# A change to a kernel

A Trainium2 kernel in raw Bass. Each change is traced through the code before it is run; then its result is given, and at the end why.

## The inputs

From the reference program:

~~~python
D_MODEL = 2048
BATCH = 1
SEQ = 512
DEPTH = 1
DEC_BATCH = 8
DEC_SEQ = 4
PAST_LEN = 2048
PAGE_SIZE = 128
A_HEADS = 16
A_HEAD_DIM = 64
A_WIDTH = A_HEADS * A_HEAD_DIM
DECAY_RANK = 64
ICLR_RANK = 64
A_COLS = 4 * A_WIDTH + DECAY_RANK + ICLR_RANK
GN_EPS = 64e-5
B_HEADS = 16
B_KV_HEADS = 4
B_GROUP = B_HEADS // B_KV_HEADS
B_HEAD_DIM = 64
B_WIDTH = B_HEADS * B_HEAD_DIM
B_KV_WIDTH = B_KV_HEADS * B_HEAD_DIM
B_COLS = 2 * B_WIDTH + 6 * B_KV_WIDTH + 3 * B_HEADS
CMP_BLOCK = 32
CMP_STRIDE = 16
SEL_BLOCK = 64
N_SELECT = 16
N_LOCAL = 2
WINDOW = 512
Q_BLOCK = 128
SEL_Q_BLOCK = 16
FORCED_SCORE = 1e4
ATTN_SCALE = B_HEAD_DIM ** -0.5
IN_COLS = A_COLS + B_COLS + 2 * D_MODEL
RMS_EPS = 1e-6
NEG = -1e30
kernel_name = 'hybrid_rwkv7_nsa_step'
~~~

The reference program's inputs, by name, type and shape:

~~~text
x_prompt: float32 [1, 512, 2048]
x_sample: float32 [8, 4, 2048]
cache_cmp_kv: float32 [1, 160, 128, 2, 4, 64]
cache_sel_kv: float32 [1, 160, 128, 2, 4, 64]
cache_win_kv: float32 [1, 8, 512, 2, 4, 64]
state_rwkv: float32 [1, 8, 16, 64, 64]
state_shift: float32 [1, 8, 4224]
page_table: int32 [8, 16]
norm_in: float32 [1, 2048]
w_in: float32 [1, 2048, 11952]
mu_shift: float32 [1, 4224]
w0: float32 [1, 1024]
w_up: float32 [1, 64, 1024]
a0: float32 [1, 1024]
a_up: float32 [1, 64, 1024]
k_k: float32 [1, 1024]
k_a: float32 [1, 1024]
r_k: float32 [1, 16, 64]
gn_w: float32 [1, 1024]
gn_b: float32 [1, 1024]
cmp_pos_k: float32 [1, 32, 64]
cmp_pos_v: float32 [1, 32, 64]
w_cmp_k: float32 [1, 64, 64]
w_cmp_v: float32 [1, 64, 64]
w_pa: float32 [1, 1024, 2048]
w_pb: float32 [1, 1024, 2048]
w_o: float32 [1, 2048, 2048]
norm_out: float32 [2048]
~~~

## The kernel

This version passes the check below. Parts that the changes do not touch are left out, as marked.

~~~python
from contextlib import ExitStack
import numpy as np
import concourse.bass as bass
from concourse import mybir
F32 = mybir.dt.float32
F32R = mybir.dt.float32r
I32 = mybir.dt.int32
ALU = mybir.AluOpType
ACT = mybir.ActivationFunctionType
AX = mybir.AxisListType
P = 128
D_MODEL = 2048
KD = D_MODEL // P
SEQ, DEC_B, DEC_T = 512, 8, 4
NS = DEC_B * DEC_T
NT = SEQ + NS
HALF = NT // 2
# ... lines 18 to 36 left out
    def link(ins):
        count[0] += 1
        ins.then_inc(sem, 1)
        eng.wait_ge(sem, count[0])
        return ins
# ... lines 42 to 44 left out
    link.restart = restart
# ... lines 46 to 62 left out
PIECES = 8
# ... lines 64 to 85 left out
class Projection:
    def __init__(self, nc, A, T, acc):
        sem = nc.alloc_semaphore
        self.nc, self.A, self.T, self.acc = nc, A, T, acc
# ... lines 90 to 100 left out
    def high(self, act, h):
# ... lines 102 to 104 left out
        self.nc.scalar.activation(self.T.Wh[h % N_SPLIT][:, :, :], self.T.raw[h % N_RAW][:, :, :], ACT.Copy)\
# ... lines 106 to 112 left out
    def piece(self, pe, g):
        s, part = divmod(g, PIECES)
# ... lines 115 to 117 left out
        if part == 0 and s >= 2:
            pe.wait_ge(self.evac_done, s - 1)
        hi, lo, acc = T.Wh[h % N_SPLIT], T.Wl[h % N_SPLIT], self.acc[s % 2]
        for k in (2 * part, 2 * part + 1):
            if s == 0:
                pe.wait_ge(self.x_ready, k + 1)
            for m, (w, x) in enumerate(((hi, T.xh), (hi, T.xl), (lo, T.xh))):
                for c in range(2):
                    ins = self.nc.tensor.matmul(acc[:, c, 0:HALF], w[:, k % KH, :], x[:, k, c * HALF:(c + 1) * HALF],
# ... lines 127 to 129 left out
    def evacuate(self, act, s, dst, scale=1.0):
        act.wait_ge(self.half_done, 2 * s + 2)
        self.nc.scalar.activation(dst.rearrange("p (a n) -> p a n", a=2), self.acc[s % 2][:, :, 0:HALF],
                                  ACT.Copy, scale=scale).then_inc(self.evac_done, 1)
# ... lines 134 to 140 left out
LAST_TOKENS = slice(SEQ - 1, NT, 4)
# ... lines 142 to 189 left out
    n, done, out, held, holder, bank = {"act": 0, "dve": 0}, {}, {}, {}, {}, {}
# ... lines 191 to 197 left out
def rwkv(nc, A, T, block):
    place, done_at, out_at, held, bank_of = job_tables()
    with ExitStack() as ctx:
        sb = lambda name, shape: ctx.enter_context(nc.sbuf_tensor(name, shape, F32))
        sem = nc.alloc_semaphore
        bank = ctx.enter_context(nc.psum_tensor("rbank", [P, 4, 512], F32))
# ... lines 204 to 206 left out
        with ExitStack() as early:
            own = lambda name, shape: early.enter_context(nc.sbuf_tensor(name, shape, F32))
            xT = own("xT", [P, KD, NT])
            sq, rs = [own(f"sq{j}", [P, NT]) for j in range(2)], own("rs", [P, NT])
# ... lines 211 to 231 left out
        S, Sd, S_nat = [sb(f"S{j}", [P, P]) for j in range(2)], sb("Sd", [P, P]), sb("S_nat", [P, P])
# ... lines 233 to 241 left out
        squared, ssum, rs_ready, xT_ready = sem("squared"), sem("ssum"), sem("rs_ready"), sem("xT_ready")
# ... lines 243 to 246 left out
        par_ready, scaled, mixed, lora_ready, tanh_done = (
            sem("r_" + n) for n in ("par_ready", "scaled", "mixed", "lora_ready", "tanh_done"))
# ... lines 249 to 293 left out
        def _(pool):
# ... lines 295 to 303 left out
            def send_tail(i, p):
                taken(pool, (i, "tail"))
                of = lambda name, rows: A[name][rows, 0:4 * A_WIDTH].rearrange("a (f p c) -> a f p c", f=4, p=8)[:, :, p, :]
                pool.dma_start(of("p_shift", slice(0, 1)), tail[0:1, :, :]).then_inc(tail_sent, 16)
                pool.dma_start(of("s_shift", slice(0, DEC_B)), tail[1:N_LAST, :, :]).then_inc(tail_sent, 16)
# ... lines 309 to 348 left out
        def _(dve):
# ... lines 350 to 355 left out
            link(v.reciprocal(rs[:, :], rs[:, :]))
# ... lines 357 to 387 left out
            dve.wait_ge(scaled, 1)
            mix(lora_in, lora, lora_mu[:, 0:1], lora_shift).then_inc(lora_ready, 1)
            def mix_pieces(p):
                def one(f):
                    dve.wait_ge(scaled, 1 + 4 * p + f + 1)
# ... lines 393 to 395 left out
            def operand_pieces(i, p):
# ... lines 397 to 413 left out
                def inverse(q):
                    if q == 0:
                        dve.wait_ge(knorm_sqrt, p + 1)
                    link(v.reciprocal(rn[:, q * P:(q + 1) * P], rn[:, q * P:(q + 1) * P]))
# ... lines 418 to 442 left out
            def normal_pieces(i):
                def inverse(q):
                    if q == 0:
                        dve.wait_ge(std_ready, i)
                    cols = slice(q * P, (q + 1) * P)
                    link(v.reciprocal(osd[:, cols], osd[:, cols]))
                def scaled():
# ... lines 450 to 456 left out
                return [*[lambda q=q: inverse(q) for q in range(4)], scaled, shifted, gate_it]
            for i in range(8):
# ... lines 459 to 469 left out
                over = lambda t: t[:, None, :].to_broadcast([P, NCH, CH])
# ... lines 471 to 484 left out
                def g_quarter(q):
                    dve.wait_ge(pe_jobs, done_at[i, f"G{q}"])
                    src = bank[:, bank_of[i, f"G{q}"], :].rearrange("p (n c) -> p n c", c=P)
                    tt(G[:, q % 2, 4 * (q // 2):4 * (q // 2) + 4, :], src,
                       m_G[:, None, :].to_broadcast([P, 4, P]), ALU.mult).then_inc(ev_dve, 1)
# ... lines 490 to 525 left out
                for n in range(NCH):
# ... lines 527 to 541 left out
                    for h, hp in enumerate((slice(0, CH), slice(CH, P))):
# ... lines 543 to 561 left out
        def _(act):
            f = nc.scalar.activation
            two = lambda t: t[:, :].rearrange("p (a n) -> p a n", a=2)
            for k in range(KD):
# ... lines 566 to 569 left out
                f(sq[k % 2][:, :], xT[:, k, :], ACT.Square).then_inc(squared, 1)
            act.wait_ge(ssum, KD)
            act.wait_ge(eps_ready, 1)
            f(two(rs), acc[0][:, :, 0:HALF], ACT.Sqrt, bias=eps[:, 0:1], scale=1.0 / D_MODEL).then_inc(rs_ready, 1)
            W.high(act, 0)
            for k in range(KD):
                act.wait_ge(xT_ready, k + 1)
                f(xh[:, k, :], xT[:, k, :], ACT.Copy).then_inc(xh_ready, 1)
# ... lines 578 to 580 left out
            def evacuate(s):
# ... lines 582 to 596 left out
                W.evacuate(act, s, dst, scale=HD ** -0.5 if c in Q_CHUNKS else 1.0)
# ... lines 598 to 609 left out
            def out(i, name, dst, src=None, func=ACT.Copy, **kw):
# ... lines 611 to 613 left out
            def scale_shift(p, fld):
                if fld == 0:
                    act.wait_ge(W.evac_done, seq_of[24 + p] + 1)
                f(u4[:, fld, :], in4[:, fld, :], ACT.Identity, scale=par2[:, p, fld:fld + 1]).then_inc(scaled, 1)
# ... lines 618 to 621 left out
            def head_zw(i, p):
                act.wait_ge(mixed, 4 * p + 2)
                f(sqk[:, :], u4[:, K_, 0:SEQ], ACT.Square, scale=par[:, p, KK_K:KK_K + 1]).then_inc(sqk_ready, 1)
                b = bank_of[i, "zw"]
                out(i, "zw", two(sw), bank[:, b:b + 2, 0:HALF], ACT.Sigmoid, bias=par[:, p, W0:W0 + 1])
            def head_za(i, p):
                b = bank_of[i, "za"]
                out(i, "za", two(a), bank[:, b:b + 2, 0:HALF], ACT.Sigmoid, bias=par[:, p, A0:A0 + 1])
# ... lines 630 to 633 left out
            def head_exps(i, p):
                act.wait_ge(cum_ready, p + 1)
                act.wait_ge(pe_jobs, done_at[i, "knorm"])
                f(Ei[:, :], cum[:, :], ACT.Exp, scale=-DECAY_SCALE).then_inc(exps_ready, 1)
                f(E0[:, :], E0[:, :], ACT.Exp, scale=DECAY_SCALE).then_inc(exps_ready, 1)
                act.wait_ge(exps_ready, 3 * p + 1)
                f(E1[:, :], cum[:, :], ACT.Exp, scale=DECAY_SCALE).then_inc(exps_ready, 1)
# ... lines 641 to 649 left out
            f(lora[:, :], lora_in[:, :], ACT.Identity, scale=lora_omu[:, 0:1]).then_inc(scaled, 1)
# ... lines 651 to 665 left out
            def squared_rest(i):
                taken(act, (i, "mean"))
                f(osq[:, :], oc[:, :], ACT.Square).then_inc(sq_ready, 1)
# ... lines 669 to 677 left out
            for i in range(8):
# ... lines 679 to 720 left out
                for h, name in enumerate(("W2a", "W2b")):
                    last = f(UV[0:CH, 0, h * CH:(h + 1) * CH], bank[0:CH, bank_of[i, name], 0:CH], ACT.Copy, scale=-1.0)
# ... lines 723 to 743 left out
        def _(pe):
            mm = nc.tensor.matmul
            pe.wait_ge(ones_set, 1)
            for k in range(KD):
                pe.wait_ge(squared, k + 1)
                for h in range(2):
                    ins = mm(acc[0][:, h, 0:HALF], ones[:, :], sq[k % 2][:, h * HALF:(h + 1) * HALF],
# ... lines 751 to 768 left out
            def head(name, i, p):
                job(i, name)
                if name in ("zw", "za"):
                    if name == "zw":
                        pe.wait_ge(wup_in[p % 2], 16 * (p // 2 + 1))
                    rows = slice(0, HD) if name == "zw" else slice(HD, P)
                    for h in range(2):
                        ins = mm(bank[:, bank_of[i, name] + h, 0:HALF], wup[p % 2][rows, :],
                                 lora[rows, h * HALF:(h + 1) * HALF], start=True, stop=True)
# ... lines 778 to 789 left out
            H = (slice(0, CH), slice(CH, P))
# ... lines 791 to 932 left out
def rest(nc, A, T, block):
# ... lines 934 to 937 left out
    with ExitStack() as ctx:
        sb = lambda name, shape: ctx.enter_context(nc.sbuf_tensor(name, shape, F32))
        ps = lambda name, shape: ctx.enter_context(nc.psum_tensor(name, shape, F32))
        sem = nc.alloc_semaphore
# ... lines 942 to 1021 left out
        def _(act):
# ... lines 1023 to 1039 left out
            def copies(s):
                n = s - FIRST
                act.wait_ge(full_tp, n + 1)
                f(u_tail[:, n * P:(n + 1) * P], tps[0:NS, 0:P], ACT.Copy).then_inc(tail_ev, 1)
                if n >= 2:
                    act.wait_ge(tok_out[n % 2], 16 * 2 * (n // 2))
                f(u_tok[n % 2][:, :, :], tpf[n % 2][:, :, :], ACT.Copy).then_inc(full_ev, 1)
            def compressed(b):
                n = place_of[b]
                act.wait_ge(proj_mm, n + 1)
                if b == DEC_B:
                    N = SEQ // STRIDE
                    f(kp_k[:, :, :], ps_c[:, 0:2, 0:N], ACT.Copy)
                    f(kp_v[:, :, :], ps_c[0:N, 2:4, :], ACT.Copy).then_inc(kv_ready, 1)
# ... lines 1054 to 1056 left out
                else:
                    if n:
                        act.wait_ge(kv_sent, 32 * n)
                    f(kv[:, :, :], ps_c[:, :, :], ACT.Copy).then_inc(kv_ready, 1)
# ... lines 1061 to 1082 left out
        def _(dve):
# ... lines 1084 to 1089 left out
            def weighted(s, pos, src, dst):
# ... lines 1091 to 1108 left out
            def sample_step(b, s):
# ... lines 1110 to 1114 left out
                weighted(s, pos_s, X[b % 2][:, :, s, :], lambda half: C[half][:, :].rearrange("p (q x) -> p q x", q=N_PAGES))
# ... lines 1116 to 1123 left out
            def prompt_step(k, s):
# ... lines 1125 to 1128 left out
                weighted(s, pos_w[:, k], src, lambda half: C[half][:, 0:2 * N].rearrange("p (g n) -> p g n", g=2))
# ... lines 1130 to 1144 left out
        def _(pe):
# ... lines 1146 to 1160 left out
            def product(b):
# ... lines 1162 to 1173 left out
                else:
                    pe.wait_ge(pooled_ready, b + 1)
                    x, k, v = pooled[b % 2], slice(0, HD), slice(HD, P)
# ... lines 1177 to 1192 left out
def rwkv_samples(nc, A, ctx):
    sb = lambda name, shape: ctx.enter_context(nc.sbuf_tensor(name, shape, F32))
    sem = nc.alloc_semaphore
    X = sb("sx", [P, DEC_T, 6, HD])
    tab = sb("stab", [P, 5, HD])
    S, prod = (sb(n, [P, HD, HD]) for n in ("sS", "s_prod"))
    w, kraw, sq, kk, b, k2, rk, o, gate = (
        sb("s_" + n, [P, DEC_T, HD]) for n in ("w", "kraw", "sq", "kk", "b", "k2", "rk", "o", "gate"))
# ... lines 1201 to 1205 left out
    o_done, sent, state_in = sem("s_o_done"), sem("s_sent"), sem("s_state_in")
    last_dim = lambda t, i: t[:, i, None, :].to_broadcast([P, HD, HD])
    over_j = lambda t: t[:, :, None].to_broadcast([P, HD, HD])
    over_d = lambda t: t[:, :, None].to_broadcast([P, DEC_T, HD])
    over_t = lambda k: tab[:, None, k, :].to_broadcast([P, DEC_T, HD])
# ... lines 1211 to 1216 left out
    def store(eng):
        eng.wait_ge(stepped, 1)
        eng.dma_start(A["s_rwkv"], S[:, :, :]).then_inc(sent, 16)
        eng.wait_ge(o_done, 1)
        eng.dma_start(A["oS"].rearrange("h n d -> (h n d)").rearrange("(p n) -> p n", p=P),
                      o[:, :, :].rearrange("p t d -> p (t d)")).then_inc(sent, 16)
        eng.wait_ge(sent, 32)
    def act_before(act):
        f = nc.scalar.activation
        act.wait_ge(loaded, 32)
        f(w[:, :, :], sw, ACT.Exp, scale=DECAY_SCALE).then_inc(act_done, 1)
# ... lines 1228 to 1230 left out
    def act_after(act):
        act.wait_ge(var_in, 1)
        nc.scalar.activation(var[:, :], var[:, :], ACT.Sqrt, bias=eps[:, 0:1], scale=1.0 / HD).then_inc(act_done, 1)
    def pool_steps(pool, between):
# ... lines 1235 to 1239 left out
        def link(ins):
            chained(ins)
            between()
        def row_sums(out):
            n = HD // 2
            while n > 1:
                link(tt(prod[:, :, 0:n], prod[:, :, 0:n], prod[:, :, n:2 * n], ALU.add))
                n //= 2
            return tt(out, prod[:, :, 0], prod[:, :, 1], ALU.add)
        for t in range(DEC_T):
            link(tt(prod[:, :, :], S[:, :, :], last_dim(kk, t), ALU.mult))
# ... lines 1251 to 1254 left out
            link(tt(prod[:, :, :], over_j(v[:, t, :]), last_dim(k2, t), ALU.mult))
            link(tt(S[:, :, :], S[:, :, :], prod[:, :, :], ALU.add))
            link(tt(prod[:, :, :], over_j(sa), last_dim(b, t), ALU.mult))
            link(tt(S[:, :, :], S[:, :, :], prod[:, :, :], ALU.subtract))
            link(tt(prod[:, :, :], S[:, :, :], last_dim(X[:, t], 0), ALU.mult))
# ... lines 1260 to 1266 left out
    def dve_before(dve):
        link = same_engine(dve, chain)
# ... lines 1269 to 1271 left out
        link(tt(sq[:, :, :], kraw[:, :, :], kraw[:, :, :], ALU.mult))
        link(red(ss[:, :], sq[:, :, :]))
# ... lines 1274 to 1276 left out
        link(stt(out=k2[:, :, :], in0=k2[:, :, :], scalar=1.0, in1=k, op0=ALU.add, op1=ALU.mult))
        dve.wait_ge(act_done, 2)
        link(vv.reciprocal(ss[:, :], ss[:, :]))
# ... lines 1280 to 1292 left out
    def dve_after(dve):
        link = same_engine(dve, chain)
# ... lines 1295 to 1298 left out
        link(tt(sq[:, :, :], oc[:, :, :], oc[:, :, :], ALU.mult))
        red(var[:, :], sq[:, :, :]).then_inc(var_in, 1)
        dve.wait_ge(act_done, 4)
        link(vv.reciprocal(var[:, :], var[:, :]))
# ... lines 1303 to 1331 left out
    engine = {"C": "dve", "S0": "dve", "S1": "dve", "CT": "act", "T0": "act", "T1": "dve", "O": "dve"}
    place, done, out, bank, held = {}, {}, {}, {}, {}
# ... lines 1334 to 1342 left out
def attend_prompt(nc, A, T, block):
    place, done_at, out_at, bank_of, held = prompt_jobs()
    with ExitStack() as ctx:
        sb = lambda name, shape: ctx.enter_context(nc.sbuf_tensor(name, shape, F32))
        sem = nc.alloc_semaphore
        bank = ctx.enter_context(nc.psum_tensor("a_bank", [P, 4, 512], F32))
# ... lines 1349 to 1356 left out
        S, PT = ([sb(f"a_{n}{j}", [P, 2, SEQ]) for j in range(2)] for n in ("S", "PT"))
# ... lines 1358 to 1360 left out
        part, tiny = [sb(f"a_part{j}", [P, HD]) for j in range(2)], sb("a_tiny", [P, 1])
# ... lines 1362 to 1368 left out
        chain, sent, stored = sem("a_chain"), sem("a_sent"), [sem(f"a_stored{j}") for j in range(2)]
# ... lines 1370 to 1389 left out
        def _(sp):
# ... lines 1391 to 1419 left out
            for w in range(len(ROWS)):
                last = N_TILE * w + N_TILE - 1
                if w % REP == 0 and w:
# ... lines 1423 to 1425 left out
                    sp.dma_start(A["obN"][:, :, g * REP * HD:(g + 1) * REP * HD],
                                 out[g % 2][:, :, :, :].rearrange("p t r d -> p t (r d)")).then_inc(sent, 16)
# ... lines 1428 to 1432 left out
            sp.dma_start(A["obN"][:, :, 3 * REP * HD:], out[1][:, :, :, :].rearrange("p t r d -> p t (r d)")).then_inc(sent, 16)
            store_samples(sp)
            sp.wait_ge(sent, 16 * G_KV)
# ... lines 1436 to 1458 left out
        def _(act):
# ... lines 1460 to 1481 left out
            def exps(u):
                w, t = divmod(u, N_TILE)
                for k in range(2):
                    background(place[f"S{k}", u])
                    taken(act, (f"S{k}", u))
                    f(S[u % 2][:, k, 0:keys(t)], S[u % 2][:, k, 0:keys(t)], ACT.Exp, scale=-1.0,
                      bias=mx[:, u % 4, k:k + 1], accum_out=sums[:, u % 4, k:k + 1]).then_inc(exp_done, 1)
            def row_exps(w):
                background(place["C", w])
                taken(act, ("C", w))
                for t in range(N_TILE):
                    f(Sc[w % 2][:, t, :], Sc[w % 2][:, t, :], ACT.Exp, scale=-1.0, bias=cmx[:, w % 2, t:t + 1],
                      accum_out=csum[:, w % 2, t:t + 1]).then_inc(c_exp, 1)
                act.wait_ge(c_exp, N_TILE * (w + 1))
                f(csum[:, w % 2, :], csum[:, w % 2, :], ACT.Identity, bias=tiny[:, 0:1]).then_inc(csum_ready, 1)
            def row_turned(w):
                background(place["CT", w])
                act.wait_ge(pe_jobs, done_at["CT", w])
                f(PTc[w % 2][:, :, :], bank[:, bank_of["CT", w], 0:P].rearrange("p (t n) -> p t n", t=N_TILE), ACT.Copy)\
# ... lines 1501 to 1516 left out
            for u in range(NU):
# ... lines 1518 to 1524 left out
                f(PT[u % 2][:, 0, 0:keys(t)], bank[:, bank_of["T0", u], 0:keys(t)], ACT.Copy).then_inc(ev_act, 1)
                act.wait_ge(inv_ready, u + 1)
                act.wait_ge(cinv_ready, w + 1)
                f(coef[:, u % 4, 0:1], inv[:, u % 4, 1:2], ACT.Identity, scale=gates[:, t, 32 + w:33 + w])
                f(coef[:, u % 4, 1:2], cinv[:, w % 2, t:t + 1], ACT.Identity, scale=gates[:, t, w:w + 1])\
# ... lines 1530 to 1541 left out
        def _(dve):
            v = nc.vector
            link = same_engine(dve, chain)
            def maxes(u):
                w, t = divmod(u, N_TILE)
                for k in range(2):
                    job = (f"S{k}", u)
                    dve.wait_ge(pe_jobs, done_at[job])
                    v.tensor_tensor_reduce(
                        out=S[u % 2][:, k, 0:keys(t)], in0=bank[:, bank_of[job], 0:keys(t)],
                        in1=bias[w % 2][:, SEQ - keys(t):SEQ], scale=-1.0, scalar=3e38,
                        op0=ALU.add, op1=ALU.min, accum_out=mx[:, u % 4, k:k + 1]).then_inc(ev_dve, 1)
            def row_maxes(w):
                dve.wait_ge(pe_jobs, done_at["C", w])
                for t in range(N_TILE):
                    last = v.tensor_tensor_reduce(
                        out=Sc[w % 2][:, t, :], in0=bank[:, bank_of["C", w], t * N_CMP_PAD:(t + 1) * N_CMP_PAD],
                        in1=cbias[w % 2][:, t, :], scale=-1.0, scalar=LOWEST,
                        op0=ALU.add, op1=ALU.min, accum_out=cmx[:, w % 2, t:t + 1])
                last.then_inc(ev_dve, 1)
            def row_inverse(w):
                dve.wait_ge(csum_ready, w + 1)
                v.reciprocal(cinv[:, w % 2, :], csum[:, w % 2, :]).then_inc(cinv_ready, 1)
            def outs(u):
                w, t = divmod(u, N_TILE)
                g, r = ROWS[w]
                if w % REP == 0 and t == 0 and g >= 2:
                    dve.wait_ge(sent, 16 * (g - 1))
                dve.wait_ge(pe_jobs, done_at["O", u])
                o = lambda k: bank[:, bank_of["O", u], k * HD:(k + 1) * HD]
                link(v.tensor_scalar(part[u % 2][:, :], o(0), inv[:, u % 4, 0:1], gates[:, t, 16 + w:17 + w],
                                     ALU.mult, ALU.mult))
                dve.wait_ge(coef_ready, u + 1)
                link(v.scalar_tensor_tensor(out=part[u % 2][:, :], in0=o(1), scalar=coef[:, u % 4, 0:1],
                                            in1=part[u % 2][:, :], op0=ALU.mult, op1=ALU.add))
                v.scalar_tensor_tensor(out=out[g % 2][:, t, r, :], in0=o(2), scalar=coef[:, u % 4, 1:2],
                                       in1=part[u % 2][:, :], op0=ALU.mult, op1=ALU.add).then_inc(ev_dve, 1)
# ... lines 1579 to 1585 left out
            for u in range(NU):
# ... lines 1587 to 1592 left out
                v.reciprocal(inv[:, u % 4, :], sums[:, u % 4, :]).then_inc(inv_ready, 1)
# ... lines 1594 to 1605 left out
        def _(pe):
# ... lines 1607 to 1632 left out
            def score(u):
                w, t = divmod(u, N_TILE)
                banks = [job(f"S{k}", u) for k in range(2)]
                for k, rows in enumerate((slice(0, HD), slice(HD, P))):
                    done(mm(banks[k][:, 0:keys(t)], q[w % 2][rows, t * P:(t + 1) * P], kT[w // REP % 2][rows, 0:keys(t)],
                            start=True, stop=True))
            def turn(u):
# ... lines 1640 to 1663 left out
            for u in range(NU):
# ... lines 1665 to 1667 left out
                turn(u)
# ... lines 1669 to 1691 left out
    engine = {"sm": "dve", "ptc": "act", "imp": "act", "imp2": "dve", "W": "dve", "K0": "dve", "K1": "dve", "K2": "dve",
              "K3": "dve", "TW": "act", "T0": "dve", "T1": "act", "T2": "act", "T3": "act", "Tn": "act", "Pn": "dve"}
    turning = ("W", "K0", "K1", "K2", "K3", "TW", "Tn", "T0", "T1", "T2", "T3")
    place, done, out, bank, held, last = {}, {}, {}, {}, {}, {}
# ... lines 1696 to 1712 left out
def attend_samples(nc, A, T, block):
    order, place, done_at, out_at, bank_of, held = sample_jobs()
    W = T.W.stage(PROMPT_CHUNKS, N_CHUNK)
    with ExitStack() as ctx:
        sb = lambda name, shape: ctx.enter_context(nc.sbuf_tensor(name, shape, F32))
        sem = nc.alloc_semaphore
        bank = ctx.enter_context(nc.psum_tensor("d_bank", [P, 4, 512], F32))
# ... lines 1720 to 1724 left out
        bias, S = sb("d_bias", [P, S_END]), sb("d_S", [P, S_WNEW])
# ... lines 1726 to 1747 left out
        o_ready, sent, chain = sem("d_o_ready"), sem("d_sent"), sem("d_chain")
# ... lines 1749 to 1818 left out
        def _(act):
# ... lines 1820 to 1845 left out
            def out(job, dst, src):
                background(place[job])
                act.wait_ge(pe_jobs, done_at[job])
                f(dst, src, ACT.Copy).then_inc(ev_act, 1)
            def row_exp(bp):
                taken(act, ("sm", bp))
                f(Sc[:, :], Sc[:, :], ACT.Exp, scale=-1.0, bias=cmn[:, 0:1], accum_out=csum[:, 0:1]).then_inc(c_exp, 1)
# ... lines 1853 to 1862 left out
            def store(bp):
                act.wait_ge(o_ready, bp + 1)
                act.dma_start(A["obS"][bp], o[bp % 2][:, :]).then_inc(sent, 16)
# ... lines 1866 to 1880 left out
            for g2 in range(2):
                rows = slice(g2 * HD, (g2 + 1) * HD)
                for gp in range(2):
                    ins = f(q[rows, :, gp, g2 * 16:(g2 + 1) * 16].rearrange("p b (t r) -> p b t r", r=REP),
                            q_raw[rows, gp, :, :].rearrange("p r (b t) -> p b t r", t=DEC_T), ACT.Copy)
# ... lines 1886 to 1891 left out
            for bp in range(N_BP):
                background(place["W", bp])
                act.wait_ge(w_max, bp + 1)
                f(S[:, S_WIN:S_SEL], S[:, S_WIN:S_SEL], ACT.Exp, scale=-1.0, bias=wmn[:, 2:3], accum_out=sums[:, 5:6])
                f(Sn[bp % 2][:, 0, :], Sn[bp % 2][:, 0, :], ACT.Exp, scale=-1.0, bias=wmn[:, 2:3], accum_out=sums[:, 6:7])\
# ... lines 1897 to 1907 left out
                f(Sn[bp % 2][:, 1, :], Sn[bp % 2][:, 1, :], ACT.Exp, scale=-1.0, bias=smn[:, 0:1], accum_out=sums[:, 4:5])\
                    .then_inc(n_exp, 1)
                for n in range(4):
                    tile = S[:, S_SEL + 512 * n:S_SEL + 512 * (n + 1)]
                    f(tile, tile, ACT.Exp, scale=-1.0, bias=smn[:, 0:1], accum_out=sums[:, n:n + 1]).then_inc(s_exp, 1)
# ... lines 1913 to 1919 left out
            act.wait_ge(sent, 16 * N_BP)
# ... lines 1921 to 1924 left out
        def _(dve):
# ... lines 1926 to 1937 left out
            def lowest(out, a, b, into):
                return ttr(out=out, in0=a, in1=b, scale=-1.0, scalar=3e38, op0=ALU.add, op1=ALU.min, accum_out=into)
# ... lines 1940 to 1944 left out
            def normalize(bp):
                dve.wait_ge(c_exp, bp + 1)
                link(v.reciprocal(csum[:, :], csum[:, :]))
                ts(Sc[:, :], Sc[:, :], csum[:, 0:1], None, ALU.mult).then_inc(c_norm, 1)
            def select(bp):
# ... lines 1950 to 1953 left out
                si = score[:, None, :].to_broadcast([P, N_SEL, N_SEL])
                sj = score[:, :, None].to_broadcast([P, N_SEL, N_SEL])
# ... lines 1956 to 1967 left out
            link(tt(row_gates, bank[:, BANK_A, 0:4 * N_GATE].rearrange("p (x h) -> p x h", h=16),
                    own_head[:, None, :].to_broadcast([P, 12, 16]), ALU.mult))
# ... lines 1970 to 1976 left out
            for bp in range(N_BP):
# ... lines 1978 to 1989 left out
                lowest(tiles, tiles, mb[:, 0:N_SEL - 1, None].to_broadcast([P, N_SEL - 1, SEL_BLOCK]), smn[:, 0:1])
                link(lowest(Sn[bp % 2][:, 1, :], Sn[bp % 2][:, 1, :], mb[:, N_SEL - 1:N_SEL].to_broadcast([P, DEC_T]), smn[:, 1:2]))
# ... lines 1992 to 2002 left out
                link(v.reciprocal(den[:, :], den[:, :]))
# ... lines 2004 to 2011 left out
                if bp >= 2:
                    dve.wait_ge(sent, 16 * (bp - 1))
# ... lines 2014 to 2019 left out
        def _(pe):
# ... lines 2021 to 2026 left out
            rows = lambda b2, gp: slice(b2 * HD + gp * 32, b2 * HD + gp * 32 + 32)
# ... lines 2028 to 2051 left out
            def turn(b, bp, n):
# ... lines 2053 to 2096 left out
            for job in order:
# ... lines 2098 to 2115 left out
                elif name in ("TW", "T0", "T1", "T2", "T3"):
                    ins = turn(b, bp, ("TW", "T0", "T1", "T2", "T3").index(name))
# ... lines 2118 to 2128 left out
KW = A_WIDTH // P
N_OUT = D_MODEL // P
N_HALVES, N_RING_M = 6 * N_OUT, 4
def merge_and_out(nc, A):
    with ExitStack() as ctx:
        sb = lambda name, shape, dt=F32: ctx.enter_context(nc.sbuf_tensor(name, shape, dt))
        sem = nc.alloc_semaphore
# ... lines 2136 to 2139 left out
        prod = sb("m_prod", [P, 2, NT])
        xr, sq = (sb("m_" + n, [P, 2, NT]) for n in ("xr", "sq"))
        oa_s, ob_s = (t[0:NS, :, :].rearrange("p a n -> p (a n)")[:, 0:1024] for t in (xr, sq))
        ident, ones, g_out, eps = sb("m_ident", [P, P]), sb("m_ones", [P, P]), sb("m_g_out", [P, KD]), sb("m_eps", [P, 1])
        own = lambda stack, name, shape, dt: stack.enter_context(nc.sbuf_tensor(name, shape, dt))
        with ExitStack() as place:
            o_hi = own(place, "m_o_hi", [P, KD, NT], F32R)
            with ExitStack() as upper:
                buf = own(upper, "m_buf", [P, KD * NT], F32)
                o_raw = own(upper, "m_o_raw", [P, KD, NT], F32)
                gT = buf[:, 0:KW * NT].rearrange("p (k n) -> p k n", n=NT)
                ob_tok = buf[:, KW * NT:KW * NT + 4096].rearrange("p (t n) -> p t n", t=4)
                sg = o_raw[:, KW:KD, :]
            m_hi, m_lo = (own(place, "m_m_" + n, [P, KD, NT], F32R) for n in ("hi", "lo"))
        h = own(ctx, "m_h", [P, KD, NT], F32)
        acc = [ctx.enter_context(nc.psum_tensor(f"m_acc{j}", [P, 2, 512], F32)) for j in range(2)]
        turn = [ctx.enter_context(nc.psum_tensor(f"m_turn{j}", [P, 512], F32)) for j in range(2)]
        sum_sq = ctx.enter_context(nc.psum_tensor("m_sum_sq", [P, 2, 512], F32))
        oa_in, ob_in, g_in = ([sem(f"m_{n}{q}") for q in range(2)] for n in ("oa_in", "ob_in", "g_in"))
        oa_s_in, ob_s_in, ident_in, g_out_in = (sem("m_" + n) for n in ("oa_s_in", "ob_s_in", "ident_in", "g_out_in"))
        w_in, gates_in = ([sem(f"m_{n}{j}") for j in range(N_RING_M)] for n in ("w_in", "gates_in"))
        x_in = [sem(f"m_x_in{j}") for j in range(2)]
        w_hi_done, w_lo_done, half_done, gated = (sem("m_" + n) for n in ("w_hi_done", "w_lo_done", "half_done", "gated"))
        sig, silu, tps, taken, o_hi_done, o_lo_done = (
            sem("m_" + n) for n in ("sig", "silu", "tps", "taken", "o_hi_done", "o_lo_done"))
        multiplied, m_sum, m_hi_done, m_lo_done = (sem("m_" + n) for n in ("multiplied", "m_sum", "m_hi_done", "m_lo_done"))
# ... lines 2166 to 2171 stand in the diff
        SCALE_AT = 2 * N_OUT + 20
        first_half = lambda n: n if n < 2 * N_OUT else 2 * n - 2 * N_OUT
        last_half = lambda n: first_half(n + 1) - 1
        AHEAD = 2
        TURN_AT = 3
        def halves_of(n):
            first = 0 if n == 0 else first_half(n) + AHEAD
            return range(first, min(first_half(n + 1) + AHEAD, N_HALVES))
        def turns_of(n):
            return (2 * (n - TURN_AT), 2 * (n - TURN_AT) + 1) if 0 <= n - TURN_AT < 4 else ()
        @block.sync
        def _(sp):
            def weights(x):
                if x < 2 * N_OUT:
                    src = A["w_mo"][x % N_OUT][:, x // N_OUT * KW:(x // N_OUT + 1) * KW, :]
                else:
                    u, k = divmod(x - 2 * N_OUT, 2)
                    src = A["w_mo"][N_OUT + u % N_OUT][:, k * KW:(k + 1) * KW, :]
# ... lines 2190 to 2193 left out
            def residual(u):
                t, c = divmod(u, N_OUT)
                sp.dma_start(xr[:, u % 2, 0:HALF], A["xT"][:, c, t * HALF:(t + 1) * HALF]).then_inc(x_in[u % 2], 16)
# ... lines 2197 to 2205 left out
                sp.dma_start(ob_tok[:, :, 512 * q:512 * (q + 1)], A["obN"][:, :, 512 * q:512 * (q + 1)]).then_inc(ob_in[q], 16)
            for n in range(2, N_RING_M):
                merge_gates(n)
            residuals = [0]
            for x in range(N_RING_M, N_HALVES):
                sp.wait_ge(w_lo_done, x - N_RING_M + 1)
                weights(x)
                if x < 2 * N_OUT:
                    sp.wait_ge(multiplied, x - N_RING_M + 1)
                    merge_gates(x)
                elif x >= 2 * N_OUT + N_RING_M and x % 2 and residuals[0] < 2 * N_OUT:
                    c = residuals[0]
                    if c < 2:
                        sp.wait_ge(taken, 2 + KW)
                    else:
                        sp.wait_ge(added, c - 1)
                    residual(c)
                    residuals[0] += 1
# ... lines 2224 to 2229 stand in the diff
                src = A["obS"][b // 2, (b % 2) * HD:(b % 2 + 1) * HD, :].rearrange("(g t r) d -> t g (r d)", g=G_KV, t=DEC_T)
                pool.dma_start(ob_s[b * DEC_T:(b + 1) * DEC_T, :].rearrange("n (g x) -> n g x", g=G_KV), src)\
                    .then_inc(ob_s_in, 16)
            for q in range(2):
                rows = slice(COL_GB + 512 * q, COL_GB + 512 * (q + 1))
# ... lines 2235 to 2246 stand in the diff
            act.dma_start(oa_s[:, :].rearrange("n (h d) -> n h d", h=16), A["oS"].rearrange("h n d -> n h d"))\
                .then_inc(oa_s_in, 16)
            act.dma_start(ident[:, :], A["ident"]).then_inc(ident_in, 16)
            def high_part(x):
                act.wait_ge(w_in[x % N_RING_M], 16 * (x // N_RING_M + 1))
                if x >= N_RING_M:
                    act.wait_ge(half_done, x - N_RING_M + 1)
                f(w_hi[x % N_RING_M][:, :, :], w[x % N_RING_M][:, :, :], ACT.Copy).then_inc(w_hi_done, 1)
            def sigmoid(n):
                act.wait_ge(gates_in[n % N_RING_M], 16 * (n // N_RING_M + 1))
                f(gates[n % N_RING_M][:, :], gates[n % N_RING_M][:, :], ACT.Sigmoid).then_inc(gated, 1)
            def o_high(k):
                cols = slice(0, SEQ if k < KW else NT)
                f(o_hi[:, k, cols], o_raw[:, k, cols], ACT.Copy).then_inc(o_hi_done, 1)
            def square(u):
                t, c = divmod(u, N_OUT)
# ... lines 2263 to 2269 stand in the diff
                f(prod[:, 0, t * HALF:(t + 1) * HALF], sum_sq[:, t, 0:HALF], ACT.Sqrt, bias=eps[:, 0:1], scale=1.0 / D_MODEL)\
                    .then_inc(rooted, 1)
            for k in range(KW):
                if k % 4 == 0:
                    act.wait_ge(oa_in[k // 4], 16)
                if k in (0, 3, 5):
                    high_part((k + 1) // 2 - (k > 0))
                o_high(k)
            act.wait_ge(taken, 1)
            f(o_hi[:, 0:KW, SEQ:NT], o_raw[:, 0:KW, SEQ:NT], ACT.Copy).then_inc(o_hi_done, 1)
            for n in range(UNITS):
                for x in halves_of(n):
                    if n or x > 2:
                        high_part(x)
                if n < 2 * N_OUT:
                    sigmoid(n)
                if 1 <= n < 3:
                    q = n - 1
                    act.wait_ge(g_in[q], 16)
                    f(sg[:, 4 * q:4 * q + 4, :], gT[:, 4 * q:4 * q + 4, :], ACT.Sigmoid).then_inc(sig, 1)
                for c in turns_of(n):
                    act.wait_ge(taken, 2 + c + 1)
                    o_high(KW + c)
                if N_OUT < n <= 2 * N_OUT:
                    c = n - 1 - N_OUT
                    act.wait_ge(m_sum, c + 1)
                    f(m_hi[:, c, :], prod[:, c % 2, :], ACT.Copy).then_inc(m_hi_done, 1)
                if n > 2 * N_OUT:
                    square(n - 1 - 2 * N_OUT)
                if n == SCALE_AT - 1:
                    root(0)
            square(2 * N_OUT - 1)
            root(1)
        @block.vector
        def _(dve):
            v = nc.vector
            link = same_engine(dve, chain)
            link(v.memset(eps[:, :], RMS_EPS))
            def low_part(x):
                dve.wait_ge(w_hi_done, x + 1)
                if x >= N_RING_M:
                    dve.wait_ge(half_done, x - N_RING_M + 1)
                j = x % N_RING_M
                v.tensor_tensor(w_lo[j][:, :, :], w[j][:, :, :], w_hi[j][:, :, :].bitcast(F32), ALU.subtract)\
                    .then_inc(w_lo_done, 1)
            def o_low(k):
                dve.wait_ge(o_hi_done, k + 1 if k < KW else k + 2)
                cols = slice(0, SEQ if k < KW else NT)
                v.tensor_tensor(o_lo[:, k, cols], o_raw[:, k, cols], o_hi[:, k, cols].bitcast(F32), ALU.subtract)\
                    .then_inc(o_lo_done, 1)
            def silu_half(q):
                dve.wait_ge(sig, q + 1)
                half = slice(4 * q, 4 * q + 4)
                v.tensor_tensor(gT[:, half, :], gT[:, half, :], sg[:, half, :], ALU.mult).then_inc(silu, 1)
            def gate_product(n):
                dve.wait_ge(half_done, last_half(n) + 1)
                dve.wait_ge(gated, n + 1)
                dst = o_raw[:, n, :] if n < N_OUT else prod[:, n % 2, :]
                v.tensor_tensor(two(dst), acc[n % 2][:, :, 0:HALF], two(gates[n % N_RING_M][:, :]), ALU.mult).then_inc(multiplied, 1)
            def merged(n):
                c = n - N_OUT
                if c >= 2:
                    dve.wait_ge(m_lo_done, c - 1)
                gate_product(n)
                dve.wait_ge(multiplied, n + 1)
                v.tensor_tensor(prod[:, n % 2, :], prod[:, n % 2, :], o_raw[:, c, :], ALU.add).then_inc(m_sum, 1)
            def merged_low(c):
                dve.wait_ge(m_hi_done, c + 1)
                v.tensor_tensor(m_lo[:, c, :], prod[:, c % 2, :], m_hi[:, c, :].bitcast(F32), ALU.subtract).then_inc(m_lo_done, 1)
            def add_residual(n):
                u = n - 2 * N_OUT
                t, c = divmod(u, N_OUT)
                dve.wait_ge(half_done, last_half(n) + 1)
                dve.wait_ge(x_in[u % 2], 16 * (u // 2 + 1))
# ... lines 2344 to 2357 stand in the diff
                elif n < 2 * N_OUT:
                    merged(n)
                else:
                    add_residual(n)
            for k in range(KW):
                if k in (0, 3, 5):
                    low_part((k + 1) // 2 - (k > 0))
                o_low(k)
            dve.wait_ge(tps, 1)
            v.tensor_copy(o_raw[:, 0:KW, SEQ:NT], turn[0][:, 0:KW * NS].rearrange("p (k n) -> p k n", n=NS)).then_inc(taken, 1)
            dve.wait_ge(o_hi_done, KW + 1)
            v.tensor_tensor(o_lo[:, 0:KW, SEQ:NT], o_raw[:, 0:KW, SEQ:NT], o_hi[:, 0:KW, SEQ:NT].bitcast(F32), ALU.subtract)\
                .then_inc(o_lo_done, 1)
            for n in range(UNITS):
                for x in halves_of(n):
                    if n or x > 2:
                        low_part(x)
                if 1 <= n < 3:
                    silu_half(n - 1)
                if n == TURN_AT:
                    dve.wait_ge(silu, 2)
                    dve.wait_ge(tps, 2)
                    v.tensor_tensor(o_raw[:, KW:KD, SEQ:NT], turn[1][:, 0:KW * NS].rearrange("p (k n) -> p k n", n=NS),
                                    gT[:, :, SEQ:NT], ALU.mult).then_inc(taken, 1)
                for c in turns_of(n):
                    dve.wait_ge(tps, 2 + c + 1)
                    v.tensor_tensor(o_raw[:, KW + c, 0:SEQ], turn[c % 2][:, :], gT[:, c, 0:SEQ], ALU.mult).then_inc(taken, 1)
                if n:
                    finish(n - 1)
                for c in turns_of(n):
                    o_low(KW + c)
                if N_OUT + 2 <= n <= 2 * N_OUT:
                    merged_low(n - 2 - N_OUT)
# ... lines 2391 to 2405 stand in the diff
            def turn_samples(j, src):
                for c in range(KW):
                    ins = mm(turn[j][:, c * NS:(c + 1) * NS], src[:, c * P:(c + 1) * P], ident[0:NS, 0:NS], start=True, stop=True)
                ins.then_inc(tps, 1)
            def turn_prompt(c):
                pe.wait_ge(ob_in[c // 4], 16)
                pe.wait_ge(taken, 1 if c == 0 else 2 if c == 1 else c + 1)
                for t in range(4):
                    ins = nc.tensor.transpose(turn[c % 2][:, t * P:(t + 1) * P], ob_tok[:, t, c * P:(c + 1) * P], ident[:, :])
                ins.then_inc(tps, 1)
            def half(x, out, tiles, x_hi, x_lo, start, stop, ready, parts=(0, 1)):
                pe.wait_ge(w_lo_done, x + 1)
                j = x % N_RING_M
                for k in tiles:
                    if ready is not None:
                        pe.wait_ge(ready[0], k + 1 + ready[1])
                    for m, (a, b) in enumerate(((w_hi, x_hi), (w_hi, x_lo), (w_lo, x_hi))):
                        for c in parts:
                            ins = mm(out[:, c, 0:HALF], a[j][:, k % KW, :], b[:, k, c * HALF:(c + 1) * HALF],
                                     start=(start and k == tiles[0] and m == 0), stop=(stop and k == tiles[-1] and m == 2))
                ins.then_inc(half_done, 1)
            def square_sum(u):
                pe.wait_ge(squared, u + 1)
                t, c = divmod(u, N_OUT)
                mm(sum_sq[:, t, 0:HALF], ones[:, :], sq[:, u % 2, 0:HALF], start=(c == 0), stop=(c == N_OUT - 1))\
                    .then_inc(summed, 1)
            lower, upper = range(KW), range(KW, KD)
            def first_unit():
                pe.wait_ge(w_lo_done, 1)
                for c in range(2):
# ... lines 2436 to 2440 left out
                    for k in lower:
                        if c == 0:
                            pe.wait_ge(o_lo_done, k + 1)
                        for m, (a, b) in enumerate(((w_hi, o_hi), (w_hi, o_lo), (w_lo, o_hi))):
                            ins = mm(acc[0][:, c, 0:HALF], a[0][:, k, :], b[:, k, c * HALF:(c + 1) * HALF],
# ... lines 2446 to 2476 left out
        before = nc.snapshot_sems()
# ... lines 2478 to 2484 left out
def laid_out(i):
# ... lines 2486 to 2491 left out
    out = {
# ... lines 2493 to 2524 left out
        "g_out": per_channel(i["norm_out"][0] if i["norm_out"].ndim > 1 else i["norm_out"]),
# ... lines 2526 to 2581 left out
_OUTS = [
    ("yT", (P, KD, NT)),
# ... lines 2584 to 2595 left out
def kernel(**inputs):
# ... lines 2597 to 2601 left out
    A = {}
    for name, a in arrays.items():
        arrays[name] = a = np.ascontiguousarray(a)
        A[name] = nc.dram_tensor(f"in_{name}", a.shape, mybir.dt.from_np(a.dtype), kind="ExternalInput").ap()
    for name, shape in _OUTS:
        A[name] = nc.dram_tensor(f"out_{name}", shape, F32, kind="ExternalOutput").ap()
    for name, shape in _SCRATCH:
        A[name] = nc.dram_tensor(f"tmp_{name}", shape, F32, kind="Internal").ap()
# ... lines 2610 to 2613 left out
    y = out["yT"].transpose(2, 1, 0).reshape(NT, D_MODEL)
    out["y_prompt"], out["y_sample"] = y[:SEQ], y[SEQ:]
    return tuple(out[n].reshape(s) for n, s in zip(_RESULTS, _SHAPES))
~~~

## The check

Each version is built for the chip and then run in the instruction-level simulator with its race detector on. The run must end, and the outputs must be finite and agree with the reference within bounds. A version can fail by a data race, a semaphore race, a deadlock, NaN or inf, wrong values, a read of memory that it has not written, or a refusal by the build. The simulator fills memory that was never written with NaN and refuses most reads of bytes that still belong to an earlier tile. The race detector takes semaphore waits and drains, with what follows from them, as order. Queue order serves between TensorE's matmuls and transposes, except in the row-tile case below; on another engine it does not order a compute instruction's write after an earlier compute instruction's read, whatever the distance. It also counts as data races, when nothing orders them, two engines on one PSUM bank and 32-partition quadrant, reads included; two matmuls from different row tiles of one tiling mode into one bank and quadrant; and two Pool instructions in which different Q7 cores both read or both write the same 16 partitions, the cores being counted from each operand's start partition. A wait on an engine's compute instruction covers its earlier compute instructions. Most reads of SBUF or PSUM bytes last written under another tensor's name are refused, padding included.

## Change 1, to the kernel above

~~~diff
--- before.py
+++ after.py
@@ -2166,6 +2166,10 @@
         added, squared, summed, rooted, scaled, sent = (
             sem("m_" + n) for n in ("added", "squared", "summed", "rooted", "scaled", "sent"))
         chain, ones_set = sem("m_chain"), sem("m_ones_set")
+        weighted, inverted, inv_copied, group_done, last_out = (
+            sem("m_" + n) for n in ("weighted", "inverted", "inv_copied", "group_done", "last_out"))
+        N_GROUP, OWN_GROUP = 4, 3
+        group = lambda t, q: h[:, N_GROUP * q:N_GROUP * (q + 1), t * HALF:(t + 1) * HALF]
         block = ctx.enter_context(nc.Block(no_gpsimd_drain=True))
         two = lambda t: t.rearrange("p (a n) -> p a n", a=2)
         UNITS = 4 * N_OUT
@@ -2224,6 +2228,10 @@
             for c in range(residuals[0], 2 * N_OUT):
                 sp.wait_ge(added, c - 1)
                 residual(c)
+            for q in range(OWN_GROUP):
+                sp.wait_ge(group_done, q + 1)
+                sp.dma_start(A["yT"][:, N_GROUP * q:N_GROUP * (q + 1), HALF:NT], group(1, q)).then_inc(last_out, 16)
+            sp.wait_ge(last_out, 16 * OWN_GROUP)
         @block.gpsimd
         def _(pool):
             for b in range(DEC_B):
@@ -2235,12 +2243,16 @@
                 pool.dma_start(gT[:, 4 * q:4 * q + 4, :], A["uT"][rows, :].rearrange("(c p) n -> p c n", p=P)).then_inc(g_in[q], 16)
             pool.dma_start(g_out[:, :], A["g_out"]).then_inc(g_out_in, 16)
             nc.gpsimd.memset(ones[:, :], 1.0).then_inc(ones_set, 1)
-            for t in range(2):
-                cols = slice(t * HALF, (t + 1) * HALF)
-                for q in range(4):
-                    pool.wait_ge(scaled, N_OUT * t + 4 * q + 4)
-                    pool.dma_start(A["yT"][:, 4 * q:4 * q + 4, cols], h[:, 4 * q:4 * q + 4, cols]).then_inc(sent, 16)
-            pool.wait_ge(sent, 128)
+            for q in range(4):
+                pool.wait_ge(scaled, 4 * q + 4)
+                pool.dma_start(A["yT"][:, 4 * q:4 * q + 4, 0:HALF], group(0, q)).then_inc(sent, 16)
+            pool.wait_ge(weighted, 2 * N_OUT)
+            pool.wait_ge(inv_copied, 1)
+            nc.gpsimd.tensor_tensor(group(1, OWN_GROUP), group(1, OWN_GROUP),
+                                    prod[:, 1, None, HALF:NT].to_broadcast([P, N_GROUP, HALF]), ALU.mult).then_inc(scaled, 1)
+            pool.wait_ge(scaled, N_OUT + 1)
+            pool.dma_start(A["yT"][:, N_GROUP * OWN_GROUP:, HALF:NT], group(1, OWN_GROUP)).then_inc(sent, 16)
+            pool.wait_ge(sent, 80)
         @block.scalar
         def _(act):
             f = nc.scalar.activation
@@ -2263,7 +2275,12 @@
                 act.wait_ge(added, u + 1)
                 if u >= 2:
                     act.wait_ge(summed, u - 1)
-                f(sq[:, u % 2, 0:HALF], h[:, c, t * HALF:(t + 1) * HALF], ACT.Square).then_inc(squared, 1)
+                part = h[:, c, t * HALF:(t + 1) * HALF]
+                f(sq[:, u % 2, 0:HALF], part, ACT.Square).then_inc(squared, 1)
+                if u == 0:
+                    act.wait_ge(g_out_in, 16)
+                act.wait_ge(squared, u + 1)
+                f(part, part, ACT.Identity, scale=g_out[:, c:c + 1]).then_inc(weighted, 1)
             def root(t):
                 act.wait_ge(summed, N_OUT * (t + 1))
                 act.wait_ge(m_lo_done, N_OUT)
@@ -2344,14 +2361,12 @@
                 v.tensor_tensor(h[:, c, t * HALF:(t + 1) * HALF], acc[n % 2][:, t, 0:HALF], xr[:, u % 2, 0:HALF], ALU.add)\
                     .then_inc(added, 1)
             def inverse(t):
-                cols = slice(t * HALF, (t + 1) * HALF)
                 dve.wait_ge(rooted, t + 1)
-                link(v.reciprocal(prod[:, 1, cols], prod[:, 0, cols]))
-                dve.wait_ge(squared, N_OUT * (t + 1))
-            def scale(t, k):
-                cols = slice(t * HALF, (t + 1) * HALF)
-                v.scalar_tensor_tensor(out=h[:, k, cols], in0=h[:, k, cols], scalar=g_out[:, k:k + 1], in1=prod[:, 1, cols],
-                                       op0=ALU.mult, op1=ALU.mult).then_inc(scaled, 1)
+                v.reciprocal(turn[t][:, 0:HALF], prod[:, 0, t * HALF:(t + 1) * HALF]).then_inc(inverted, 1)
+                dve.wait_ge(inverted, t + 1)
+                dve.wait_ge(weighted, N_OUT * (t + 1))
+            def scale(k):
+                v.tensor_tensor(h[:, k, 0:HALF], h[:, k, 0:HALF], turn[0][:, 0:HALF], ALU.mult).then_inc(scaled, 1)
             def finish(n):
                 if n < N_OUT:
                     gate_product(n)
@@ -2391,15 +2406,16 @@
                 if n == 2 * N_OUT:
                     merged_low(N_OUT - 1)
                 if n == SCALE_AT:
-                    dve.wait_ge(g_out_in, 16)
                     inverse(0)
                 if SCALE_AT <= n < SCALE_AT + N_OUT // 2:
                     for k in range(2):
-                        scale(0, 2 * (n - SCALE_AT) + k)
+                        scale(2 * (n - SCALE_AT) + k)
             finish(UNITS - 1)
             inverse(1)
-            for k in range(N_OUT):
-                scale(1, k)
+            v.tensor_copy(prod[:, 1, HALF:NT], turn[1][:, 0:HALF]).then_inc(inv_copied, 1)
+            for q in range(OWN_GROUP):
+                v.tensor_tensor(group(1, q), group(1, q), turn[1][:, None, 0:HALF].to_broadcast([P, N_GROUP, HALF]), ALU.mult)\
+                    .then_inc(group_done, 1)
         @block.tensor
         def _(pe):
             mm = nc.tensor.matmul
~~~

### Trace

1. Hunks in order.
- H1: new semaphores `weighted`, `inverted`, `inv_copied`, `group_done`, `last_out`. `group(t, q)` is `h[:, 4q:4q+4, t*272:(t+1)*272]`, shape [128, 4, 272].
- H2: SP stores groups (1,0..2) to `yT`, waiting on `group_done`, counting on `last_out`.
- H3: Pool stores the four groups of half 0, multiplies group (1,3) by `prod[:, 1, HALF:NT]`, increments `scaled`, stores it, waits `sent` 80.
- H4: ACT `square(u)` also multiplies `h` in place by `g_out[:, c]` and increments `weighted`.
- H5: `inverse(t)` writes the reciprocal into PSUM `turn[t][:, 0:HALF]`; `scale(k)` reads `turn[0]`; the wait on `squared` becomes a wait on `weighted`.
- H6: the DVE wait on `g_out_in` is removed; after `inverse(1)` come a copy `turn[1]` to `prod[:, 1, HALF:NT]` and three group multiplies.

2. Constants. N_OUT = 16, UNITS = 64, SCALE_AT = 52, HALF = 272, u = 0..31, t = u // 16. No new SBUF or PSUM tensor is allocated.

3. ACT in-place write in `square(u)`. The Square reads `part`, then the Identity overwrites it on the same engine. `act.wait_ge(squared, u + 1)` lies between them; u = 0 waits 1, u = 16 waits 17, u = 31 waits 32. Only ACT increments `squared`, once per call, in order u = 0..30 at n = 33..63 and 31 after the loop. The DVE write of `part` is covered by `act.wait_ge(added, u + 1)`. `g_out` is read after `act.wait_ge(g_out_in, 16)` at u = 0, and DVE no longer reads it, so the removed wait leaves no reader uncovered. Arithmetic: the sum of squares uses `sq`, taken before the weighting, and h·g·inv is the old product in another order.

4. Reciprocal into `turn[t]`. The output is fp32, so it is a 4-byte PSUM write by VectorE, which is legal; 272 columns fit the 512 of one bank. Who touched these banks earlier? PE writes `turn[c % 2]` for c = 0..7 and DVE reads each after `dve.wait_ge(tps, 2 + c + 1)`; c = 7 waits for 10, the last increment. So every PE write is finished. Are DVE's own earlier reads ordered before the new write? The read for c = 7 increments `taken` to 10. ACT does `act.wait_ge(taken, 2 + c + 1)`, then `o_high(KW + c)`, and DVE's `o_low(15)` waits `o_hi_done` 17. That chain orders all DVE instructions up to the c = 7 read. ACT never names `turn` in the printed lines, so no second engine shares the bank. The bytes are written and read under the name `m_turn{t}`.

5. `scale(k)` on half 0, n = 52..59, k = 0..15. `dve.wait_ge(inverted, 1)` orders the read of `turn[0]` after its write. `dve.wait_ge(weighted, 16)` orders the in-place update after ACT's writes for u = 0..15. One input is in PSUM, within the one-PSUM-input rule of the Trainium skill page "PSUM — Partial Sum Buffer". `scaled` runs 1..16 and Pool waits for 4, 8, 12, 16 before each store.

6. Cycle at n = 52? `inverse(0)` needs `rooted` 1 and `weighted` 16. ACT runs `square(15)` at n = 48 and `root(0)` at n = 51, after `square(18)`, which needs `added` 19. DVE's `finish(50)` at n = 51 gives u = 18, `added` = 19, before it blocks. The new ACT waits are on its own instruction and on a Pool DMA issued early. At the end `inverse(1)` needs `weighted` 32, which `square(31)` gives ahead of `root(1)`. Every wait is reachable.

7. Semaphore `scaled`, now incremented by DVE and Pool. Could Pool's increment meet a wait meant for DVE's? Pool passes `wait_ge(scaled, 16)` at q = 3 before issuing its multiply, so its increment is the 17th, and `pool.wait_ge(scaled, N_OUT + 1)` has exactly one meeting increment. `sent`: 4 + 1 DMAs × 16 = 80, waited only at the full total. `last_out`: 3 × 16 = 48, likewise at the full total.

8. Copy into `prod[:, 1, HALF:NT]`. Earlier readers of `prod[:, 1, :]` are ACT's `m_hi` copy (c = 15) and DVE's `merged_low(15)`. `root(t)` does `act.wait_ge(m_lo_done, N_OUT)` and DVE waits `rooted` 2, which orders both. The source `turn[1]` is covered by `dve.wait_ge(inverted, 2)`. Pool reads the copy after `pool.wait_ge(inv_copied, 1)`, and all 272 columns it reads were just written.

9. Group multiplies on DVE, q = 0..2, chunks 0..11 of half 1. `weighted` 32 covers ACT's writes. The PSUM input is `turn[1][:, None, 0:HALF]` broadcast to [128, 4, 272], a zero step on a free dimension; the partition comes from dim 0 alone. The three touch disjoint chunks. SP waits `group_done` 1, 2, 3 before the stores of chunks 0..3, 4..7, 8..11.

10. Pool multiply on group (1,3), chunks 12..15. All operands are in SBUF, which GpSimd requires; that is what the copy in step 8 supplies. `pool.wait_ge(weighted, 32)` orders it after ACT's writes, and through `added` after DVE's. All operands start at partition 0 over 128 partitions, so each Q7 core keeps its own 16 partitions, the same mapping as the earlier `memset(ones)`. Does it collide with DVE's concurrent multiplies? Those write chunks 0..11, Pool writes 12..15, disjoint bytes. The block has `no_gpsimd_drain=True`, but Pool waits for its own completion (`scaled` 17) and for `sent` 80 before it ends.

11. Coverage of `yT`. Half 0: q = 0..3, chunks 0..15, by Pool. Half 1: chunks 0..11 by SP, `N_GROUP * OWN_GROUP:` = 12..15 by Pool. Every element is stored once, and source and destination are both [128, 4, 272]. Half-0 stores may still be in flight while half-1 columns are updated; the byte ranges differ within each row.

12. Neighbours on ACT. The Identity of u and the Square of u + 1 touch different chunks or halves. `root(t)` writes `prod[:, 0, ...]` as before; `root(1)` writes columns 272..543 while the reciprocal of t = 0 read 0..271. `sq[:, u % 2]` reuse stays behind `act.wait_ge(summed, u - 1)`. The PE lines 2446 to 2476 and the semaphore handling at 2476 to 2484 are left out, so the number of free semaphores cannot be counted; five are added against the 256 on the core, of which some are reserved.

13. Weighing. No unordered access, ambiguous wait, cycle or unwritten read follows from the printed lines. The riskiest new access is the VectorE write into `turn[t]` after its own earlier reads, closed by `dve.wait_ge(o_hi_done, k + 1 if k < KW else k + 2)` through ACT's wait on `taken`. Next is the Pool multiply, closed by `pool.wait_ge(weighted, 2 * N_OUT)` and `pool.wait_ge(inv_copied, 1)`. The remaining risk is a refusal by the build over semaphores or the broadcast operands. The version is expected to pass.

Verdict before the run: it passes the check (chance of passing: 82 in 100).

### Result

The version passed the check. It also gave the right result on a Trainium2 chip.

## Why change 1 passed

A near version failed with a data race:

~~~text
PsumBankConflict: PSUM bank conflict (core 0): DVE READ(m_turn1) and the earlier Activation READ(m_turn1) both use PSUM bank 5, partitions 0-31, and nothing orders them: the earlier instruction is Activation instruction #1577 and engine DVE is only synchronized with Activation instructions through #1576.
Prior Instruction I-30404 : ACT Activation wait:S[m_inverted]>=2 out=[dt.float32@m_prod_set+816:[[1088, 128], [1, 272]]] in=[dt.float32@m_turn1_set:[[512, 128], [1, 272]], 0, 1, 0] func=ActivationFunctionType.Copy  update:S[m_inv_copied]++1
[cut]
~~~

From that version to this one:

~~~diff
--- before.py
+++ after.py
@@ -2318,6 +2318,4 @@
             square(2 * N_OUT - 1)
             root(1)
-            act.wait_ge(inverted, 2)
-            f(prod[:, 1, HALF:NT], turn[1][:, 0:HALF], ACT.Copy).then_inc(inv_copied, 1)
         @block.vector
         def _(dve):
@@ -2415,4 +2413,5 @@
             finish(UNITS - 1)
             inverse(1)
+            v.tensor_copy(prod[:, 1, HALF:NT], turn[1][:, 0:HALF]).then_inc(inv_copied, 1)
             for q in range(OWN_GROUP):
                 v.tensor_tensor(group(1, q), group(1, q), turn[1][:, None, 0:HALF].to_broadcast([P, N_GROUP, HALF]), ALU.mult)\
~~~

The easiest place to break is the tail after `inverse(1)`. There `turn[1]` is read four times: once to fill `prod[:, 1, HALF:NT]` for Pool, which cannot access PSUM, and three times by the group multiplies.

The deciding rule comes from the Trainium skill page "PSUM — Partial Sum Buffer" and from the check. Two engines on one bank and quadrant collide unless something orders them, read against read included.

This version issues the copy as `v.tensor_copy(prod[:, 1, HALF:NT], turn[1][:, 0:HALF])`. VectorE is then the only engine on that bank in the tail, and `dve.wait_ge(inverted, t + 1)` puts all four reads after the reciprocal's write.

The near version issued the copy on ScalarE behind `act.wait_ge(inverted, 2)`. That wait orders the copy after the write, but DVE never waited on `inv_copied`; only Pool does. The message shows this case. I-30404 is the Activation Copy from `m_turn1` into `m_prod`, Activation instruction #1577, and DVE was synchronized only through #1576, likely `root(1)` by way of `rooted`. The DVE read of bank 5 is likely the first group multiply. Message and skill page agree. The near version on a chip: not run.

The trace in hindsight. No step that bears on the verdict is found false. Step 3 is wrong that the product is taken "in another order": the old `scalar_tensor_tensor` also multiplied by `g_out` first and by the reciprocal second. Step 12 counts the printed line `before = nc.snapshot_sems()` among the left-out ones, which are 2478 to 2484. Step 4 decided it with "ACT never names `turn` in the printed lines, so no second engine shares the bank", and steps 8 and 9 kept the copy and the multiplies on DVE. The trace ranked the write into `turn[t]` as the riskiest access and did not single out the engine of the copy, which is where the near version broke. Step 12 rested on left-out lines for PE and the semaphore count. The pass settles both doubts of step 13: the build accepted the five new semaphores and the broadcast operands, and the chip run gave the right result.

To carry over. When a change moves a value into PSUM and several instructions read it, list the engine of every reader. Reads of one bank and quadrant from two engines need a wait between them, and waiting on the writer alone does not give it.
